# A change to a kernel

A Trainium2 kernel in raw Bass. Each change is traced through the code before it is run; then its result is given, and at the end why.

## The inputs

From the reference program:

~~~python
D_MODEL = 1024
BATCH = 1
SEQ = 512
DEPTH = 1
GRID_W = 64
CTX_LEN = 256
NORM_EPS = 1e-6
N_MOD = 6
NA_HEADS = 16
NA_HEAD_DIM = 64
NA_WIDTH = NA_HEADS * NA_HEAD_DIM
NA_KH = 8
NA_KW = 16
ROPE_BASE = 10000.0
SSD_WIDTH = 2 * D_MODEL
SSD_HEAD_DIM = 64
SSD_HEADS = SSD_WIDTH // SSD_HEAD_DIM
SSD_GROUPS = 4
SSD_STATE = 128
SSD_CONV = 5
SSD_CHUNK = 128
SSD_XBC = SSD_WIDTH + 2 * SSD_GROUPS * SSD_STATE
N_EXPERTS = 16
EXPERT_FF = 2048
EC_CAPACITY_FACTOR = 2
IN_COLS = 3 * NA_WIDTH + SSD_WIDTH + SSD_XBC + 2 * SSD_HEADS + 2 * D_MODEL
RW_HEADS = 8
RW_HEAD_DIM = 64
RW_DIM = RW_HEADS * RW_HEAD_DIM
W_LORA = 64
A_LORA = 64
G_LORA = 128
GN_EPS = 64e-5
MLA_HEADS = 8
QK_NOPE = 64
QK_ROPE = 32
V_HEAD = 64
Q_LORA = 384
KV_LORA = 256
ROPE_THETA = 10000.0
Q_BLOCK = 128
N_GROUPS = 4
EXPERTS_PER_GROUP = 8
N_EXPERTS_2 = N_GROUPS * EXPERTS_PER_GROUP
TOP_K = 2
D_EXPERT = 256
EXPERT_BLOCK = 256
RW_COLS = 3 * RW_DIM + W_LORA + A_LORA + G_LORA
GATE_COLS = 2 * D_MODEL
def setup_inputs(seed=0):
    out = dict(first_inputs(seed))
    for name, value in second_inputs(seed + 1).items():
        if name != "x":
            out[name + "_2"] = value
    return out
def setup_inputs(seed=0):
    import zlib
    import numpy as np
    out = dict(_drawn_inputs(seed))
    spreads = {}
    factors = {'norm_post_ffn': 3.226,
     'na_rpb': 6.68,
     'rw_w_up_2': 30.433,
     'rw_k_k_2': 20.048,
     'rw_k_a_2': 12.867,
     'rw_gn_w_2': 20.608,
     'rw_gn_b_2': 23.609,
     'mla_g_qa_2': 4.077,
     'mla_g_kva_2': 4.847,
     'moe_b_group_2': 17.904,
     'moe_b_router_2': 19.22,
     'final_norm_g_2': 7.696,
     'ffn_norm_g_2': 5.316}
    for name, (base, spread) in spreads.items():
        noise = np.random.default_rng([zlib.crc32(name.encode()), seed]).standard_normal(out[name].shape)
        drawn = base * np.exp(spread * noise) if base else spread * noise
        out[name] = jnp.asarray(drawn.astype(out[name].dtype))
    for name, factor in factors.items():
        out[name] = (out[name] * factor).astype(out[name].dtype)
    return out
~~~

## The kernel

This version passes the check below. Parts that the changes do not touch are left out, as marked.

~~~python
from contextlib import ExitStack, nullcontext
import numpy as np
import concourse.bass as bass
from concourse import mybir
P = 128
D = 1024
KD = D // P
L = 512
LT = L // P
CTX = 256
CT_TILES = CTX // P
EPS = 1e-6
# ... lines 13 to 22 left out
WIN_W = 16
# ... lines 24 to 73 left out
    half = HD // 4
# ... lines 75 to 121 left out
    at, out = 0, {}
# ... lines 123 to 128 left out
class Steps:
    def __init__(self, eng, sem, start=0):
        self.eng, self.sem, self.start, self.n = eng, sem, start, 0
    def __call__(self, ins):
        self.n += 1
        ins.then_inc(self.sem, 1)
        self.eng.wait_ge(self.sem, self.start + self.n)
class Kernel:
    def __init__(self, nc, dram):
        self.nc, self.dram = nc, dram
        self.offsets, self.n_constants = constant_offsets()
        self.loaded = {}
        self.just_cleared = set()
# ... lines 142 to 153 left out
    first, last = CONST_GROUPS[group]
# ... lines 155 to 157 left out
    for name, (at_col, n) in k.offsets.items():
# ... lines 159 to 164 left out
    ctx = ExitStack()
# ... lines 166 to 170 left out
    def sb(name, shape, dt=F32):
        return ctx.enter_context(k.nc.sbuf_tensor(f"{label}_{name}", shape, dt))
    def ps(name, shape):
        return ctx.enter_context(k.nc.psum_tensor(f"{label}_{name}", shape, F32))
    def sem(name):
        sems.append(k.semaphore(f"{label}_{name}"))
        return sems[-1]
    return ctx, sb, ps, sem
def load(k, label, moves):
    ctx, sb, ps, sem = stage(k, label)
    with ctx:
        moved = sem("moved")
        block = ctx.enter_context(k.nc.Block(no_gpsimd_drain=True))
        @block.sync
        def _(sp):
            for dst, src in moves:
                sp.dma_start(dst, src).then_inc(moved, 16)
            sp.wait_ge(moved, 16 * len(moves))
class Residual:
    def __init__(self, k, name):
        self.k, self.name = k, name
        self.scope = ExitStack()
        self.tile = self.scope.enter_context(k.nc.sbuf_tensor(name, [P, LT, D], F32, side="right"))
        self.loaded = k.semaphore(f"{name}_loaded")
    def start_load(self, src):
        ctx, sb, ps, sem = stage(self.k, f"{self.name}_load")
# ... lines 197 to 199 left out
            def _(sp):
                sp.dma_start(self.tile[:, :, :], rows_view(src)).then_inc(self.loaded, 16)
# ... lines 202 to 207 left out
    for _ in range(n):
        pe.matmul(bank[:, 0:P], k.const("ones"), k.const("ident"), start=True, stop=True)
class RowNorm:
    def __init__(self, k, x, xT, scale_cols=None, branch=None, gain_cols=None, xn=None, rstd=None, x_loaded=None):
        self.k, self.x, self.xT, self.scale = k, x, xT, scale_cols
        self.branch, self.gain, self.rstd, self.x_loaded = branch, gain_cols, rstd, x_loaded
        self.xn = branch if branch is not None else xn
        self.by_tokens = scale_cols is None
# ... lines 216 to 226 left out
        self.act_step, self.dve_step, self.diag_ready, self.spread_ready, self.branch_root, self.added, self.root, self.row_ready = (
            sem(n) for n in ("act_step", "norm_step", "diag_ready", "spread_ready", "branch_root", "added", "root", "row_ready"))
# ... lines 229 to 236 left out
        link = Steps(act, self.act_step)
# ... lines 238 to 259 left out
        link = Steps(dve, self.dve_step)
# ... lines 261 to 298 left out
    def turn(self, pe, after=None):
# ... lines 300 to 322 left out
def transpose_rows(k, label, x, nt, nf, xT, scale=None, raw_gate=None):
    nc = k.nc
    ctx, sb, ps, sem = stage(k, label)
# ... lines 326 to 328 left out
        block = ctx.enter_context(nc.Block(no_gpsimd_drain=True))
        if raw_gate is not None:
            @block.scalar
            def _(act):
                for m in range(0, KD, 2):
                    act.activation(raw_gate[:, m:m + 2, :], raw_gate[:, m:m + 2, :], ACT.Sigmoid).then_inc(gate_ready, 1)
                act.wait_ge(gate_ready, KD // 2)
        @block.tensor
        def _(pe):
            for j in range(nf):
                if j >= 4:
                    pe.wait_ge(tile_free, j - 3)
                for t in range(nt):
                    last = pe.transpose(pt[:, j % 4, t * P:(t + 1) * P], x[:, t, j * P:(j + 1) * P], k.const("ident"))
                last.then_inc(tile_ready, 1)
# ... lines 344 to 352 left out
def at(t, i):
    return t[:, bass.ds(i, 1), :].rearrange("p a n -> p (a n)")
class WeightsAhead:
    def __init__(self, k, scope, name, side="left", first=None):
# ... lines 357 to 360 left out
        self.tiles = [own[:, 0], own[:, 1]] if first is None else [first]
        for b in range(2):
            sems.append(k.semaphore(f"{name}_loaded{b}"))
        self.loaded, self.count, self.pending = sems, 0, None
    def place_second(self, scope):
        self.tiles.append(scope.enter_context(self.k.nc.sbuf_tensor(self.name, [P, KD * 512], F32)))
    def buffer(self, b, kt, width):
        return self.tiles[b][:, 0:kt * width].rearrange("p (k n) -> p k n", n=width)
    def load_first(self, sp, b, w, kt, width):
        source = w.rearrange("(k p) n -> p k n", p=P)[:, :, b * width:(b + 1) * width]
        sp.dma_start(self.buffer(b, kt, width), source).then_inc(self.loaded[b], 16)
        self.pending = (kt, width)
    def start(self, w, kt, width):
        ctx, sb, ps, sem = stage(self.k, f"{self.name}_start")
# ... lines 375 to 377 left out
            def _(sp):
                for b in range(2):
                    self.load_first(sp, b, w, kt, width)
def project(k, label, w, kt, width, n_chunks, groups, evacuate=None, engine="vector", link_steps=0, buffers=(), ahead=None, then=None, first=None, side=None, also=None):
    nc = k.nc
    ctx, sb, ps, sem = stage(k, label)
    with ctx:
        if ahead is None:
            tile = sb("wt", [P, 2, kt, width])
# ... lines 387 to 391 left out
        assert coming in (None, (kt, width))
        acc = ps("acc", [P, 4, 512])
        extra = [sb(n, s) for n, s in buffers]
# ... lines 395 to 397 left out
        product_ready, product_taken = sem("product_ready"), sem("product_taken")
        out_step = sem("out_step")
        block = ctx.enter_context(nc.Block(no_gpsimd_drain=True))
        w_view = w.rearrange("(k p) n -> p k n", p=P)
        pairs = n_chunks // 2
        per = len(groups(wt[0], 0))
        assert n_chunks % 2 == 0 and 2 * per % 4 == 0
        @block.sync
        def _(sp):
# ... lines 407 to 411 left out
            if pairs > 1:
                with sp.Fori(1, pairs) as i:
                    for b in range(2):
                        sp.wait_ge(product_ready, (2 * i + (b - 1)) * per)
                        sp.dma_start(wt[b], w_view[:, :, bass.ds((2 * i + b) * width, width)]).then_inc(loaded[b], 16)
            if then is not None:
                for b in range(2):
                    sp.wait_ge(product_ready, (n_chunks - 1 + b) * per)
# ... lines 420 to 422 left out
            def _(act):
                side.load(act)
        @block.tensor
        def _(pe):
            with (pe.Fori(0, pairs) if side is None else nullcontext(0)) as i:
                for b in range(2):
                    pe.wait_ge(loaded[b], 16 * i + (before + 16))
                    for g, (stat, mov, rows, cols, _) in enumerate(groups(wt[b], 2 * i + b)):
                        bank = (b * per + g) % 4
                        pe.wait_ge(product_taken, (2 * i + b) * per + (g + 1))
                        for j in range(kt):
                            last = pe.matmul(acc[0:rows, bank, 0:cols], stat(j), mov(j), start=(j == 0), stop=(j == kt - 1))
                        last.then_inc(product_ready, 1)
# ... lines 436 to 439 left out
        def take(eng):
            eng.sem_inc(product_taken, 4)
            if first is not None:
                first(eng)
            with (eng.Fori(0, pairs) if side is None else nullcontext(0)) as i:
                link = Steps(eng, out_step, i * (2 * per * link_steps))
                for b in range(2):
                    for g, (_, _, rows, cols, place) in enumerate(groups(wt[b], 2 * i + b)):
                        eng.wait_ge(product_ready, (2 * i + b) * per + (g + 1))
                        product = acc[0:rows, (b * per + g) % 4, 0:cols]
# ... lines 450 to 458 left out
                assert link.n == 2 * per * link_steps
            if side is not None:
                side.finish(eng)
        if engine == "vector":
            block.vector(take)
        else:
            block.scalar(take)
    if ahead is not None:
# ... lines 467 to 472 stand in the diff
ADA_FIRST = 4
ADA_CHUNKS = 6 * D // ADA
def ada_weights(k, n):
    return k.dram["w_ada"][0].rearrange("(k p) n -> p k n", p=P)[:, :, n * ADA:(n + 1) * ADA]
def ada_product(pe, place, cs, wt):
    for j in range(KD):
        for q in range(4):
            last = pe.matmul(place[q * 32:(q + 1) * 32, 0:P], cs[:, j, :], wt[:, j, q * P:(q + 1) * P], start=(j == 0), stop=(j == KD - 1))
# ... lines 481 to 483 left out
def opening(k, x_in, sets, cs, x, c, hT, hT_tiled, hcT, constants, chunks, later, ahead, w_first):
    nc = k.nc
    vec, taps, mod, scales, gains, gnorm = k.first
    ctx, sb, ps, sem = stage(k, "open")
    with ctx:
# ... lines 489 to 493 left out
        acc, pt, xf, cf = ps("acc", [P, 512]), ps("pt", [P, 512]), ps("xf", [P, 4, 512]), ps("cf", [P, 2, 512])
# ... lines 495 to 499 left out
        product_ready, spread_ready, flipped, mod_ready, scaled, dve_step = (
            sem(n) for n in ("product_ready", "spread_ready", "flipped", "mod_ready", "scaled", "dve_step"))
        xf_ready, xf_taken, tiled_taken, cf_ready, cf_taken = (sem(n) for n in ("xf_ready", "xf_taken", "tiled_taken", "cf_ready", "cf_taken"))
        block = ctx.enter_context(nc.Block(no_gpsimd_drain=True))
# ... lines 504 to 507 left out
        def _(sp):
            sp.dma_start(*constants).then_inc(const_loaded, 16)
            for i, (vectors, cols) in enumerate(sets):
                a = 0
                for v in vectors:
                    sp.dma_start(rows[a:a + v.shape[0], i, :], v).then_inc(rows_loaded[i], 16)
# ... lines 514 to 518 left out
            for dst, src, loaded in later:
                sp.dma_start(dst, src).then_inc(loaded, 16)
        @block.gpsimd
        def _(pool):
            pool.memset(cs[:, :, :], 0.0).then_inc(cleared, 1)
# ... lines 524 to 606 left out
    def __init__(self, k, cs, wt):
        self.k, self.cs, self.wt = k, cs, wt
        self.mod, self.vec, self.scales, self.gains = k.first[2], k.first[0], k.first[3], k.first[4]
        self.steps = ADA_CHUNKS - ADA_FIRST
    def place(self, sb, ps, sem):
        self.spread = sb("spread", [P, P])
        self.acc, self.pt = ps("ada_acc", [P, 512]), ps("ada_pt", [P, 512])
        self.chunk_loaded = [sem("chunk_loaded0"), sem("chunk_loaded1")]
        self.product_ready, self.spread_ready, self.flipped, self.mod_ready, self.mod_step = (
            sem(n) for n in ("ada_product", "spread_ready", "ada_flipped", "mod_ready", "mod_step"))
# ... lines 617 to 640 left out
        link = Steps(dve, self.mod_step)
# ... lines 642 to 650 left out
    S = WIN_W // 2
    grid = x.rearrange("p (r c) -> p r c", c=GRID_W)
    place = tiled.rearrange("p (t n) -> p t n", n=P)[:, tiles]
# ... lines 654 to 659 left out
def row_tiles(x):
    return x.rearrange("p (r i c) -> p r i c", i=LT, c=WIN_W)
def rope_evacuation(k, cos, sin, to_tiles):
    half = HD // 4
# ... lines 664 to 678 left out
    ctx, sb, ps, sem = stage(k, "na")
    units = [(pair, i) for pair in range(HEADS // 2) for i in range(LT)]
# ... lines 681 to 692 left out
        scored, topped, exped, normed, flipped, flip_taken, valued, taken, dve_step = (
            sem(x) for x in ("scored", "topped", "exped", "normed", "flipped", "flip_taken", "valued", "taken", "dve_step"))
        block = ctx.enter_context(nc.Block(no_gpsimd_drain=True))
# ... lines 696 to 703 left out
            def tile(x, heads, s):
                return x[:, heads, s].rearrange("p h (r c) -> p h r c", c=WIN_W)
# ... lines 706 to 831 left out
    def __init__(self, k):
        self.k, self.scope, self.slots = k, ExitStack(), []
        self.loaded = [k.semaphore(f"conv_loaded{n}") for n in range(CONV_SLOTS)]
        self.early = ExitStack()
    def place(self, scope, name, n, side):
        tile = scope.enter_context(self.k.nc.sbuf_tensor(name, [P, n, KD, CONV_CHUNK * P], F32, side=side))
        self.slots += [tile[:, i] for i in range(n)]
# ... lines 839 to 843 left out
        ctx, sb, ps, sem = stage(self.k, f"conv_start{chunks.start}")
# ... lines 845 to 847 left out
            def _(sp):
                for dst, src, loaded in moves:
                    sp.dma_start(dst, src).then_inc(loaded, 16)
                for c in chunks:
                    self.load(sp, c)
# ... lines 853 to 861 left out
    ctx, sb, ps, sem = stage(k, "conv")
# ... lines 863 to 870 left out
        prod, sums = flip[:, 1, :], (flip[:, 0, :], flip_c[:, 0, :], flip_c[:, 1, :])
# ... lines 872 to 876 left out
        product_ready, step, exp_in, exp_out, ln_in, a_ready, sums_ready, decays_ready = (
            sem(x) for x in ("product_ready", "step", "exp_in", "exp_out", "ln_in", "a_ready", "sums_ready", "decays_ready"))
# ... lines 879 to 888 left out
        block = ctx.enter_context(nc.Block(no_gpsimd_drain=True))
# ... lines 890 to 1187 left out
    ctx, sb, ps, sem = stage(k, "ssd")
    GW = HG * 64
    units = []
# ... lines 1191 to 1209 left out
        off_ready, off_taken, diag_ready, diag_taken, y_done, dve_step = (
            sem(x) for x in ("off_ready", "off_taken", "diag_ready", "diag_taken", "y_done", "dve_step"))
        block = ctx.enter_context(nc.Block(no_gpsimd_drain=True))
        def tile(u):
            return u[2] if u[0] else LT + u[2]
# ... lines 1215 to 1320 left out
def z_gate_norm(k, hT, w_z, ahead, y, xs, skip, skip_loaded, gnorm, yT, w_next):
    nc = k.nc
    ctx, sb, ps, sem = stage(k, "z")
    GW = SSD_W // SSD_G
    pieces = [(g, t) for g in range(SSD_G) for t in range(LT)]
    with ctx:
# ... lines 1327 to 1329 left out
        acc, flip = ps("acc", [P, 4, 512]), ps("flip", [P, 2, 512])
        loaded = [(ahead.loaded[b], ahead.count) for b in range(2)]
        product_ready, product_taken, skipped_ready, gated, squared, root_ready = (
            sem(x) for x in ("product_ready", "product_taken", "skipped_ready", "gated", "squared", "root_ready"))
        normed, flipped, flip_taken, dve_step = (sem(x) for x in ("normed", "flipped", "flip_taken", "dve_step"))
        block = ctx.enter_context(nc.Block(no_gpsimd_drain=True))
# ... lines 1336 to 1380 left out
        def _(act):
# ... lines 1382 to 1390 left out
            for i in range(len(pieces)):
                act.wait_ge(product_ready, i + 1)
                if i >= 4:
                    act.wait_ge(gated, i - 3)
                act.activation(zt[:, i % 4, :], acc[:, i % 4, :], ACT.Silu).then_inc(product_taken, 1)
# ... lines 1396 to 1399 left out
        def _(dve):
            link = Steps(dve, dve_step)
            def gate(i):
# ... lines 1403 to 1423 left out
            for i in range(len(pieces) - 5, len(pieces)):
                scaled(i)
                take(i - 2)
            for i in range(len(pieces) - 2, len(pieces)):
# ... lines 1428 to 1444 stand in the diff
    width = branch_width(feats)
    per = width // P
    def groups(wt, c):
        return [(lambda j, m=m: wt[:, j, m * P:(m + 1) * P], lambda j: inT[:, j, :], P, L, at(uT, per * c + m)) for m in range(per)]
    def merge(dve, link, product, place, c, g, extra):
        s = place if gate is None else at(gate, per * c + g)
        if from_tiles:
# ... lines 1452 to 1457 left out
def project_rows_onto(k, label, w, kt, xT, residual, n_chunks, ahead, also=None):
# ... lines 1459 to 1466 left out
    project(k, label, w, kt, 512, n_chunks, groups, add, ahead=ahead, first=wait_loaded, also=also)
def project_rows(k, label, w, kt, xT, out, n_chunks, width=512, ahead=None, then=None, also=None):
    def groups(wt, c):
        return [(lambda j, t=t: xT[:, j, t * P:(t + 1) * P], lambda j: wt[:, j, :], P, width, out[:, t, bass.ds(c * width, width)])
                for t in range(LT)]
    project(k, label, w, kt, width, n_chunks, groups, ahead=ahead, then=then, also=also)
class GateTiles:
    def __init__(self, k, weights, loaded, hT, place):
        self.k, self.weights, self.loaded, self.hT, self.place = k, weights, loaded, hT, place
        self.issued = self.taken_tiles = 0
    def enter(self, ps, sem):
        self.acc = ps("gate_acc", [P, 2, 512])
        self.ready, self.taken = sem("gate_ready"), sem("gate_taken")
        assert self.issued == KD * self.taken_tiles
        self.first = self.taken_tiles
    def advance(self, pe, n):
        while self.issued < n:
            m, j = self.issued // KD, self.issued % KD
            local = m - self.first
            if j == 0:
                if m % 4 == 0:
                    pe.wait_ge(*self.loaded[m // 4])
                if local >= 2:
                    pe.wait_ge(self.taken, local - 1)
# ... lines 1491 to 1495 left out
    def take(self, eng, raw=False):
# ... lines 1497 to 1505 left out
def first_mixer(k, x_in, dump=None):
# ... lines 1507 to 1517 left out
    def tile(scope, name, shape):
        return scope.enter_context(nc.sbuf_tensor(name, shape, F32))
    with ExitStack() as outer:
        uT = tile(outer, "uT", [P, KD, L])
        conv_weights = ConvWeights(k)
        with ExitStack() as mid:
            hT = tile(mid, "hT", [P, KD, L])
            hcT = tile(mid, "hcT", [P, KD, CTX])
            tiled_scope = ExitStack()
            hT_tiled = tiled_scope.enter_context(nc.sbuf_tensor("hT_tiled", [P, KD, L], F32, side="right"))
# ... lines 1528 to 1530 left out
            with ExitStack() as s:
                mask_move = place_constants(k, s, "na")
                base = tile(s, "na_base", [P, HEADS, 2, P])
                mask_loaded, rope_loaded, base_loaded = (k.semaphore(f"{n}_loaded") for n in ("na_mask", "na_rope", "na_base"))
                kc, vc = tile(s, "kc", [P, KD, CTX]), tile(s, "vc", [P, CT_TILES, D])
                q, key, v = tile(s, "q", [P, KD, L]), tile(s, "key", [P, KD, L]), tile(s, "v", [P, LT, D])
                w_q, w_k, w_v = (w_in[:, a:a + D] for a in (COL_Q, COL_K, COL_V))
                with ExitStack() as s2:
# ... lines 1539 to 1557 left out
                    project(k, "p_kc", w_k, KD, 512, 2, cols_of(hcT, CTX, kc), ahead=ahead, then=(w_v, KD, 512))
                    project(k, "p_vc", w_v, KD, 512, 2,
                            lambda wt, c: [(lambda j, t=t: hcT[:, j, t * P:(t + 1) * P], lambda j: wt[:, j, :], P, 512,
                                            vc[:, t, bass.ds(c * 512, 512)]) for t in range(CT_TILES)], ahead=ahead, then=(w_q, KD, 512))
                    project(k, "p_q", w_q, KD, 512, 2, cols_of(hT, L, q), rope_evacuation(k, "na_cos_q", "na_sin_q", True), link_steps=3,
# ... lines 1563 to 1571 stand in the diff
                    ahead = WeightsAhead(k, s2, "ahead_na")
                    ahead.start(w_gate, KD, 512)
                    neighbourhood_attention(k, q, key, kc, v, vc, base, (mask_loaded, base_loaded))
                    early = conv_weights.early
                    w_dt, bias_dt, a_log = (early.enter_context(nc.sbuf_tensor(n, s, F32, side="right")) for n, s in (
                        ("w_dt", [P, KD, 64]), ("bias_dt", [P, 64]), ("a_log", [P, 64])))
                    steps_loaded = k.semaphore("steps_loaded")
                    steps_moves = [(w_dt[:, :, :], w_in[:, COL_DT:COL_DT + 64].rearrange("(k p) n -> p k n", p=P), steps_loaded)]
                    for i, d in enumerate(("fwd", "bwd")):
                        for place, name in ((bias_dt, "ssd_dt_bias_"), (a_log, "ssd_a_log_")):
# ... lines 1582 to 1588 stand in the diff
                y = tile(s, "y", [P, LT, SSD_W])
                xsc, skip = tile(s, "xsc", [P, CT_TILES, SSD_W]), tile(s, "skip", [P, SSD_H])
                skip_loaded = k.semaphore("skip_loaded")
                ahead = WeightsAhead(k, s, "ahead_ssd", first=xsc[:, :, :].rearrange("p a n -> p (a n)"))
                w_z, w_gate = w_in[:, COL_Z:COL_Z + SSD_W], w_in[:, COL_GSSD:COL_GSSD + D]
                with ExitStack() as s1:
                    dt, a = tile(s1, "dt", [P, N_SEG, 64]), tile(s1, "a", [P, N_SEG, 64])
# ... lines 1596 to 1611 left out
                    ssd_scan(k, xs, xsc, bcT[:, 4:8, :], b_rows, bc_rows, dec, mix_rows, y, z_loads)
                dump("y", y)
                ahead.place_second(s)
                yT = tile(s, "yT", [P, SSD_W // P, L])
                z_gate_norm(k, hT, w_z, ahead, y, xs, skip, skip_loaded, gnorm, yT, (w_gate, KD, 512))
                k.clear([skip_loaded])
# ... lines 1618 to 1627 stand in the diff
EC_Q = D * EC_FF // P // PIECE
EC_S = EC_FF * D // P // PIECE
EC_SLOTS = 8
class ExpertRing:
    def __init__(self, k, scope, label, slots, order, source):
        sems = [k.semaphore(f"{label}_loaded{r}") for r in range(slots)]
        scope.callback(lambda: k.clear(sems))
        self.k, self.label, self.loaded, self.slots, self.order, self.source = k, label, sems, slots, order, source
        self.tile = scope.enter_context(k.nc.sbuf_tensor(f"{label}_ring", [P, slots, PIECE], F32))
        self.index = {job: n for n, job in enumerate(order)}
# ... lines 1638 to 1641 left out
        place, loaded, _ = self.view(*self.order[n])
# ... lines 1643 to 1661 left out
HM_HEAD = HM_SLOTS - 2
# ... lines 1663 to 1667 left out
class RoundsRing:
    def __init__(self, k, scope, last):
# ... lines 1670 to 1681 left out
    def complete(self, scope):
        self.places[HM_HEAD] = scope.enter_context(self.k.nc.sbuf_tensor("hm_ring_late", [P, PIECE], F32))[:, :]
        self.rows = scope.enter_context(self.k.nc.sbuf_tensor("hm_again_rows", [P, 2 * LT], mybir.dt.uint32))
    def load_first(self, sp, slots):
        for n in slots:
            sp.dma_start(*second_weights(self.k, self.places[n], *self.order[n])).then_inc(self.first_loaded[n], 16)
    def enter(self, sem):
        self.loaded, self.again = ([sem(f"{what}{n}") for n in range(HM_SLOTS)] for what in ("loaded", "again"))
# ... lines 1690 to 1697 left out
        for place, rows, expert in parts:
# ... lines 1699 to 1702 left out
            link(dve.tensor_scalar(self.rows[:, i * LT:(i + 1) * LT], self.k.const("tokens"), float(L + i * L + beyond), None, ALU.add))
# ... lines 1704 to 1713 left out
def stream_experts(k, ring, x, rstd, rank, gate, scale_cols, shift_cols, out):
    nc = k.nc
    ctx, sb, ps, sem = stage(k, "ec")
    FT = EC_FF // P
    BANKS = EC_FF // 512
# ... lines 1719 to 1725 left out
        wide, acc, piece = ps("wide", [P, BANKS, 512]), ps("acc", [P, 2, 512]), ps("piece", [P, 2, 512])
# ... lines 1727 to 1976 left out
        def _(sp):
            sp.dma_start(w, w_source).then_inc(router_loaded, 16)
            for n in range(ring.slots):
                ring.load(sp, n)
# ... lines 1981 to 2023 left out
        def _(act):
            norm.act_rows(act)
            act.wait_ge(exp_in, 1)
            act.activation(aff[:, :, :], aff[:, :, :], ACT.Exp).then_inc(exp_out, 1)
# ... lines 2028 to 2056 left out
    def tile(scope, name, shape):
        return scope.enter_context(nc.sbuf_tensor(name, shape, F32))
# ... lines 2059 to 2156 left out
        def _(pe):
            gates.advance(pe, 6 * KD)
        @block.scalar
        def _(act):
            for _ in range(3):
                gates.take(act)
# ... lines 2163 to 2260 left out
        def _(pe):
            for n, (p, t) in enumerate(jobs):
                if n >= 4:
                    pe.wait_ge(taken[n % 2], n // 2 - 1)
                for i, src in enumerate((Q, R, K, B)):
                    last = pe.transpose(bank[:, n % 4, i * P:(i + 1) * P], src[:, t, p * P:(p + 1) * P], k.const("ident"))
                last.then_inc(flipped, 1)
        @block.vector
        def _(dve):
            for n, (p, t) in enumerate(jobs):
                if n % 2 == 0:
                    dve.wait_ge(flipped, n + 1)
                    dve.tensor_copy(T4[:, p, t].rearrange("p i n -> p (i n)"), bank[:, n % 4, :]).then_inc(taken[0], 1)
        @block.scalar
        def _(act):
            for n, (p, t) in enumerate(jobs):
                if n % 2:
                    act.wait_ge(flipped, n + 1)
                    act.activation(T4[:, p, t].rearrange("p i n -> p (i n)"), bank[:, n % 4, :], ACT.Copy).then_inc(taken[1], 1)
# ... lines 2280 to 2313 left out
        def flat(x):
            return x.rearrange("p a n -> p (a n)")
# ... lines 2316 to 2555 left out
        def _(pool):
            for t in range(LT):
                v = z[:, t, 2 * RW_D:3 * RW_D]
                pool.tensor_tensor(heads(v), heads(v), spread(bonus, t), ALU.mult).then_inc(bonus_ready, 1)
# ... lines 2560 to 2648 left out
            def merge(m):
                dve.wait_ge(product_ready, m + 1)
                dve.tensor_tensor(uT[:, m, :], acc[:, m % 4, :], uT[:, m, :], ALU.mult).then_inc(product_taken, 1)
# ... lines 2652 to 2743 left out
        def _(pool):
            for h in range(MLA_H):
                pool.tensor_copy(kT[MLA_NOPE:MLA_QK, h, :], krT[MLA_NOPE:MLA_QK, :]).then_inc(kr_ready, 1)
            pool.wait_ge(kr_ready, MLA_H)
# ... lines 2748 to 2852 left out
        def _(sp):
            for b in range(2):
                sp.wait_ge(gates.ready, 4 * (b + 1))
                then(sp, b)
# ... lines 2857 to 2900 left out
def latent_attention(k, hT, y, uT, o, down, positions, ahead, w_gate, gate, w_next):
    nc = k.nc
    vec2 = k.second
    def tile(scope, name, shape):
        return scope.enter_context(nc.sbuf_tensor(name, shape, F32))
# ... lines 2906 to 2941 left out
        def _(act):
            norm.act_rows(act)
        @block.tensor
        def _(pe):
            norm.turn(pe)
        @block.vector
        def _(dve):
            norm.dve_rows(dve)
def second_mixer(k, x_in, dump=None):
# ... lines 2951 to 2954 left out
    def tile(scope, name, shape):
        return scope.enter_context(nc.sbuf_tensor(name, shape, F32))
# ... lines 2957 to 2959 left out
    w_rkv = w_in[:, 0:3 * RW_D]
    n_down = MLA_Q + MLA_KV + MLA_ROPE
    w_down = w_in[:, COL_MQ:COL_MQ + n_down]
    uT = tile(k.second_scope, "u2T", [P, KD, L])
    with ExitStack() as mid:
        hT, y = tile(mid, "h2mT", [P, KD, L]), tile(mid, "rw_y", [P, LT, RW_D])
        mla_const = place_constants(k, mid, "mla")
        pos_i = mid.enter_context(nc.sbuf_tensor("mla_pos", [P, LT], I32))
        with ExitStack() as s:
# ... lines 2969 to 2972 left out
            def right(scope, name, shape):
                return scope.enter_context(nc.sbuf_tensor(name, shape, F32, side="right"))
            lora_loaded, rows_loaded, const_loaded = (k.semaphore(f"rw_{n}_loaded") for n in ("lora", "rows", "const"))
            gate_loaded = [k.semaphore(f"rw_gate_loaded{b}") for b in range(2)]
            with ExitStack() as sl:
                lora = [tile(sl, "lora_w", [P, KD, 256])] + [tile(sl, n, [P, RW_D]) for n in ("lora_up", "lora_g_up", "lora_w0", "lora_a0")]
                with ExitStack() as s1:
# ... lines 2980 to 2986 left out
                    def early_loads(sp):
# ... lines 2988 to 2995 left out
                        for dst, name in zip(k_rows[0:2], ("rw_k_k_2", "rw_k_a_2")):
                            sp.dma_start(dst[:, :], k.dram[name][0:1, :].to_broadcast([P, RW_D])).then_inc(rows_loaded, 16)
                        sp.dma_start(k_rows[2][:, :], k.dram["rw_r_k_2"].rearrange("a h d -> a (h d)").to_broadcast([P, RW_D])).then_inc(rows_loaded, 16)
                        sp.dma_start(*const_move).then_inc(const_loaded, 16)
                        for b in range(2):
# ... lines 3001 to 3007 stand in the diff
                rw_lora(k, hT, vec2[:, W2_MU + 12:W2_MU + 14], (lora, lora_loaded, 16 * 6), gates, lw, a, g)
            rw_shift(k, z, mu, gates)
            with ExitStack() as s1:
                Q, R, K_, B = (tile(s1, n, [P, LT, RW_D]) for n in ("rw_Q", "rw_R", "rw_K", "rw_B"))
                D_next = tile(s1, "rw_D", [P, RW_PAIRS, RW_CH])
# ... lines 3013 to 3027 left out
                def late_loads(sp):
# ... lines 3029 to 3031 left out
                    for dst, name in zip(norm_rows, ("rw_gn_w_2", "rw_gn_b_2")):
                        sp.dma_start(dst[:, :], k.dram[name][0:1, :].to_broadcast([P, RW_D])).then_inc(norm_loaded, 16)
# ... lines 3034 to 3044 left out
        with ExitStack() as s:
            o, gate = tile(s, "mla_o", [P, LT, MLA_H * 64]), tile(s, "mla_gate", [P, KD, L])
# ... lines 3047 to 3053 left out
    project_rows_onto(k, "p_out2", k.dram["w_out_2"][0], KD, uT, k.residual, 2, ahead,
                      also=lambda sp: k.rounds_ring.load_first(sp, range(HM_HEAD)))
    late.close()
    low.close()
def route_experts(k, norm, scale, constants, ring, rank, place, first, share, rounds, xn_rows, ordered):
# ... lines 3059 to 3061 left out
    with ctx:
# ... lines 3063 to 3073 left out
        score, count = ps("score", [P, 512]), ps("count", [P, 512])
# ... lines 3075 to 3091 left out
        def _(pool):
            pool.wait_ge(loaded, 64)
            pool.tensor_tensor(scaled[:, :, :], w[:, :, :], scale.unsqueeze(2).to_broadcast([P, KD, N]), ALU.mult).then_inc(scaled_ready, 1)
# ... lines 3095 to 3114 left out
        def _(act):
            norm.act_rows(act)
            act.wait_ge(exp_in, 1)
            act.activation(prob[:, :, :], prob[:, :, :], ACT.Exp).then_inc(exp_out, 1)
            act.wait_ge(gap_in, 1)
            act.activation(share[:, 1, :], share[:, 1, :], ACT.Exp).then_inc(gap_out, 1)
# ... lines 3121 to 3208 left out
        def _(sp):
            for n in range(HM_SLOTS, len(ring.order)):
                kind, u, _ = ring.order[n - HM_SLOTS]
                sp.wait_ge({"gu": gu_done, "down": down_done}[kind], u + 1)
                ring.load(sp, n)
# ... lines 3214 to 3404 left out
        def _(sp):
            sp.dma_start(gain[:, :], k.dram["final_norm_g_2"].unsqueeze(0).to_broadcast([P, D])).then_inc(loaded, 16)
            for t in range(LT):
                sp.wait_ge(row_ready, t + 1)
                sp.dma_start(out_rows[:, t, :], y[:, t, :]).then_inc(stored, 16)
            sp.wait_ge(stored, 16 * LT)
        @block.scalar
        def _(act):
            link = Steps(act, act_step)
            act.preload_act_table(ACT.Sqrt)
            for t in range(LT):
                link(act.activation(square[:, :], x[:, t, :], ACT.Square, accum_out=ss[:, t:t + 1]))
                act.activation(rstd[:, t:t + 1], ss[:, t:t + 1], ACT.Sqrt, scale=1.0 / D, bias=k.const("eps")).then_inc(root_ready, 1)
# ... lines 3418 to 3429 left out
    def tile(scope, name, shape, dt=F32):
        return scope.enter_context(nc.sbuf_tensor(name, shape, dt))
# ... lines 3432 to 3456 left out
    def tile(scope, name, shape):
        return scope.enter_context(nc.sbuf_tensor(name, shape, F32))
# ... lines 3459 to 3487 left out
~~~

## The check

Each version is built for the chip and then run in the instruction-level simulator with its race detector on. The run must end, and the outputs must be finite and agree with the reference within bounds. A version can fail by a data race, a semaphore race, a deadlock, NaN or inf, wrong values, a read of memory that it has not written, or a refusal by the build. The simulator fills memory that was never written with NaN and refuses most reads of bytes that still belong to an earlier tile.

## Change 1, to the kernel above

~~~diff
--- before.py
+++ after.py
@@ -467,6 +467,171 @@
         ahead.count += 16 * pairs
         if then is None:
             ahead.pending = None
+class HalfSums:
+    def __init__(self, x, kt, sums):
+        h, n = kt // 2, x.shape[2] // 2
+        self.x11, self.x12, self.x21, self.x22 = (x[:, b * h:(b + 1) * h, t * n:(t + 1) * n] for t in range(2) for b in range(2))
+        self.both, self.less, self.gap, self.rest = (sums[:, i * h * n:(i + 1) * h * n].rearrange("p (k n) -> p k n", n=n) for i in range(4))
+    def make(self, eng, made, start=0):
+        for n, (dst, a, b, op) in enumerate(((self.both, self.x21, self.x22, ALU.add), (self.less, self.both, self.x11, ALU.subtract),
+                                             (self.gap, self.x11, self.x21, ALU.subtract), (self.rest, self.x12, self.less, ALU.subtract))):
+            if n in (1, 3):
+                eng.wait_ge(made, start + n)
+            eng.tensor_tensor(dst, a, b, op).then_inc(made, 1)
+PRODUCTS = 14
+PRODUCT_BANKS = 6
+def halved_project(k, label, w, kt, width, n_chunks, x, sums, extra, out, by_tokens, ahead, then=None, also=None, squash=False, merge=None):
+    nc = k.nc
+    ctx, sb, ps, sem = stage(k, label)
+    units = n_chunks // 2
+    half = kt // 2
+    with ctx:
+        wt = [ahead.buffer(b, kt, width) for b in range(2)]
+        loaded, before, coming = ahead.loaded, ahead.count, ahead.pending
+        assert coming in (None, (kt, width)) and n_chunks % 2 == 0
+        acc = ps("acc", [P, PRODUCT_BANKS, 512])
+        X = HalfSums(x, kt, sums)
+        gap, turned = (extra[:, i * half * width:(i + 1) * half * width].rearrange("p (k n) -> p k n", n=width) for i in range(2))
+        product_ready, copied, added, made, folded = (sem(n) for n in ("product_ready", "copied", "added", "made", "folded"))
+        pool_step, dve_step, pool_merged, dve_merged = (sem(n) for n in ("pool_step", "dve_step", "pool_merged", "dve_merged"))
+        block = ctx.enter_context(nc.Block(no_gpsimd_drain=True))
+        w_view = w.rearrange("(k p) n -> p k n", p=P)
+        w11, w21, w12, w22 = wt[0][:, 0:half], wt[0][:, half:kt], wt[1][:, 0:half], wt[1][:, half:kt]
+        per = width // P // 2
+        def place(u, t, n, i):
+            c = 2 * u + n
+            if by_tokens:
+                return out[:, 2 * t + i, c * width:(c + 1) * width]
+            m = c * 2 * per + i * per
+            return out[:, m:m + per, t * 256:(t + 1) * 256]
+        def product_of(u, n):
+            bank = acc[:, (PRODUCTS * u + n) % PRODUCT_BANKS]
+            return bank[:, 0:width] if by_tokens else bank[:, 0:per * 256].rearrange("p (m n) -> p m n", n=256)
+        @block.sync
+        def _(sp):
+            if also is not None:
+                also(sp)
+            if coming is None:
+                for b in range(2):
+                    sp.dma_start(wt[b], w_view[:, :, b * width:(b + 1) * width]).then_inc(loaded[b], 16)
+            for u in range(units):
+                for b in range(2):
+                    if u + 1 < units or then is not None:
+                        if b == 0:
+                            sp.wait_ge(folded, 4 * (u + 1))
+                        else:
+                            sp.wait_ge(product_ready, PRODUCTS * u + 12)
+                    if u + 1 < units:
+                        c = 2 * (u + 1) + b
+                        sp.dma_start(wt[b], w_view[:, :, c * width:(c + 1) * width]).then_inc(loaded[b], 16)
+                    elif then is not None:
+                        ahead.load_first(sp, b, *then)
+        @block.gpsimd
+        def _(pool):
+            X.make(pool, made)
+            if merge is not None:
+                link = Steps(pool, pool_step)
+                for u in range(units):
+                    for count, t, c, i in ((1, 0, 0, 0), (2, 0, 0, 1), (7, 1, 1, 0), (9, 1, 1, 1), (11, 0, 1, 0), (12, 0, 1, 1)):
+                        pool.wait_ge(added, PRODUCTS * u + count)
+                        merge(pool, link, pool_merged, t, (2 * u + c) * 2 * per + i * per, per)
+                pool.wait_ge(pool_merged, 6 * per * units)
+        @block.tensor
+        def _(pe):
+            def taken(q):
+                u, n = q // PRODUCTS, q % PRODUCTS
+                if n < 2:
+                    pe.wait_ge(copied, 2 * u + n + 1)
+                else:
+                    pe.wait_ge(added, PRODUCTS * u + (8 + 2 * (n - 8) if n in (8, 9) else n - 1 if n < 8 else n + 1))
+            def product(u, n, a, b):
+                for i in range(2):
+                    q = PRODUCTS * u + 2 * n + i
+                    if q >= PRODUCT_BANKS:
+                        taken(q - PRODUCT_BANKS)
+                    bank = acc[:, q % PRODUCT_BANKS]
+                    for m in [None] if by_tokens else range(per):
+                        for j in range(half):
+                            if by_tokens:
+                                dst, stat, mov = bank[:, 0:width], a[:, j, i * P:(i + 1) * P], b[:, j, :]
+                            else:
+                                at_col = (i * per + m) * P
+                                dst, stat, mov = bank[:, m * 256:(m + 1) * 256], b[:, j, at_col:at_col + P], a[:, j, :]
+                            last = pe.matmul(dst, stat, mov, start=(j == 0), stop=(j == half - 1))
+                    last.then_inc(product_ready, 1)
+            for u in range(units):
+                pe.wait_ge(loaded[0], before + 16 * (u + 1))
+                product(u, 0, X.x11, w11)
+                product(u, 1, X.x12, w21)
+                pe.wait_ge(made, 2)
+                pe.wait_ge(folded, 4 * u + 3)
+                product(u, 2, X.less, turned)
+                product(u, 3, X.both, w12)
+                pe.wait_ge(made, 3)
+                product(u, 4, X.gap, gap)
+                pe.wait_ge(made, 4)
+                product(u, 5, X.rest, w22)
+                pe.wait_ge(folded, 4 * u + 4)
+                product(u, 6, X.x22, gap)
+        @block.scalar
+        def _(act):
+            for u in range(units):
+                for i in range(2):
+                    act.wait_ge(product_ready, PRODUCTS * u + 1 + i)
+                    act.activation(place(u, 1, 0, i), product_of(u, i), ACT.Copy).then_inc(copied, 1)
+                if squash:
+                    for count, t, c, i in ((1, 0, 0, 0), (2, 0, 0, 1), (7, 1, 1, 0), (9, 1, 1, 1), (11, 0, 1, 0), (12, 0, 1, 1), (13, 1, 0, 0), (14, 1, 0, 1)):
+                        act.wait_ge(added, PRODUCTS * u + count)
+                        act.activation(place(u, t, c, i), place(u, t, c, i), ACT.Sigmoid)
+        @block.vector
+        def _(dve):
+            link = Steps(dve, dve_step)
+            for u in range(units):
+                dve.wait_ge(loaded[0], before + 16 * (u + 1))
+                dve.wait_ge(loaded[1], before + 16 * (u + 1))
+                if u:
+                    dve.wait_ge(product_ready, PRODUCTS * u)
+                dve.tensor_tensor(gap, w22, w12, ALU.subtract).then_inc(folded, 1)
+                dve.wait_ge(folded, 4 * u + 1)
+                dve.tensor_tensor(w12, w12, w11, ALU.subtract).then_inc(folded, 1)
+                dve.wait_ge(folded, 4 * u + 2)
+                dve.tensor_tensor(turned, w22, w12, ALU.subtract).then_inc(folded, 1)
+                done = PRODUCTS * u
+                for i in range(2):
+                    dve.wait_ge(product_ready, done + 3 + i)
+                    dve.wait_ge(copied, 2 * u + 1 + i)
+                    dve.tensor_tensor(place(u, 0, 0, i), place(u, 1, 0, i), product_of(u, 2 + i), ALU.add).then_inc(added, 1)
+                for i in range(2):
+                    dve.wait_ge(product_ready, done + 5 + i)
+                    dve.wait_ge(added, done + 1 + i)
+                    dve.tensor_tensor(place(u, 1, 0, i), place(u, 1, 0, i), product_of(u, 4 + i), ALU.add).then_inc(added, 1)
+                for i in range(2):
+                    dve.wait_ge(product_ready, done + 7 + i)
+                    dve.wait_ge(added, done + 3 + i)
+                    dve.tensor_tensor(place(u, 0, 1, i), place(u, 1, 0, i), product_of(u, 6 + i), ALU.add).then_inc(added, 1)
+                for i in range(2):
+                    dve.wait_ge(product_ready, done + 9 + i)
+                    dve.wait_ge(added, done + 5 + i)
+                    dve.tensor_tensor(place(u, 1, 1, i), place(u, 0, 1, i), product_of(u, 8 + i), ALU.add).then_inc(added, 1)
+                    dve.tensor_tensor(place(u, 1, 0, i), place(u, 1, 0, i), product_of(u, 8 + i), ALU.add).then_inc(added, 1)
+                dve.wait_ge(folded, 4 * u + 3)
+                dve.tensor_tensor(gap, w21, turned, ALU.subtract).then_inc(folded, 1)
+                for i in range(2):
+                    dve.wait_ge(product_ready, done + 11 + i)
+                    dve.wait_ge(added, done + 7 + 2 * i)
+                    dve.tensor_tensor(place(u, 0, 1, i), place(u, 0, 1, i), product_of(u, 10 + i), ALU.add).then_inc(added, 1)
+                for i in range(2):
+                    dve.wait_ge(product_ready, done + 13 + i)
+                    dve.wait_ge(added, done + 8 + 2 * i)
+                    dve.tensor_tensor(place(u, 1, 0, i), place(u, 1, 0, i), product_of(u, 12 + i), ALU.add).then_inc(added, 1)
+                    if merge is not None:
+                        dve.wait_ge(added, done + 13 + i)
+                        merge(dve, link, dve_merged, 1, 2 * u * 2 * per + i * per, per)
+    ahead.count += 16 * units
+    if then is None:
+        ahead.pending = None
+def flat(x):
+    return x[:, :, :].rearrange("p a n -> p (a n)")
 V_BADA, V_PREMIX, V_POSTMIX, V_PREFFN, V_POSTFFN, V_C, V_CCTX, V_CONVB = 0, 48, 56, 64, 72, 80, 88, 96
 SH1, SC1, GA1, SH2, SC2, GA2 = (KD * i for i in range(6))
 ADA = 512
@@ -1428,17 +1593,26 @@
                 take(i)
             dve.wait_ge(flip_taken, len(pieces))
     ahead.count += 16 * (SSD_G // 2)
-def gated_branch(k, label, w_gate, hT, w, feats, inT, uT, add, ahead, then=None, from_tiles=False):
+def gated_branch(k, label, w_gate, hT, w, feats, inT, uT, add, ahead, spaces, then=None, from_tiles=False):
     nc = k.nc
+    gate_sums, gate_extra, sums, extra, product = spaces
     with ExitStack() as outer:
         gate = outer.enter_context(nc.sbuf_tensor(f"{label}_gate", [P, KD, L], F32))
-        def gate_groups(wt, c):
-            return [(lambda j, m=m: wt[:, j, m * P:(m + 1) * P], lambda j: hT[:, j, :], P, L, at(gate, 4 * c + m)) for m in range(4)]
-        def sigmoid(act, link, product, place, c, g, extra):
-            return act.activation(place, product, ACT.Sigmoid)
         width = branch_width(feats)
-        project(k, label + "_g", w_gate, KD, 512, 2, gate_groups, sigmoid, engine="scalar", ahead=ahead, then=(w, feats, width))
-        branch(k, label, w, feats, inT, uT, gate, add, ahead, then, from_tiles)
+        halved_project(k, label + "_g", w_gate, KD, 512, 2, hT, gate_sums, gate_extra, gate, False, ahead, then=(w, feats, width), squash=True)
+        def merge(eng, link, merged, t, m, n):
+            tokens = slice(t * L // 2, (t + 1) * L // 2)
+            for i in range(m, m + n):
+                p, s, u = product[:, i, tokens], gate[:, i], uT[:, i]
+                if from_tiles:
+                    tiles = slice(t * LT // 2, (t + 1) * LT // 2)
+                    eng.tensor_tensor(row_tiles(u)[:, :, tiles], p.rearrange("p (i r c) -> p r i c", i=LT // 2, c=WIN_W), row_tiles(s)[:, :, tiles], ALU.mult).then_inc(merged, 1)
+                elif add:
+                    link(eng.tensor_tensor(p, p, s[:, tokens], ALU.mult))
+                    eng.tensor_tensor(u[:, tokens], u[:, tokens], p, ALU.add).then_inc(merged, 1)
+                else:
+                    eng.tensor_tensor(u[:, tokens], p, s[:, tokens], ALU.mult).then_inc(merged, 1)
+        halved_project(k, label + "_b", w, feats, width, D // width, inT, sums, extra, product, False, ahead, then=then, merge=merge)
 def branch_width(feats):
     return min(512, KD * 512 // feats)
 def branch(k, label, w, feats, inT, uT, gate, add, ahead, then=None, from_tiles=False):
@@ -1563,9 +1737,9 @@
                             buffers=(("same", [P, 2, L]), ("other", [P, 2, L])), ahead=ahead, then=(w_k, KD, 512), first=wait_rope, side=late)
                     project(k, "p_k", w_k, KD, 512, 2, cols_of(hT_tiled, L, key), rope_evacuation(k, "na_cos_k", "na_sin_k", False), link_steps=3,
                             buffers=(("same", [P, 2, L]), ("other", [P, 2, L])), ahead=ahead, then=(w_v, KD, 512), also=order_columns)
-                    project(k, "p_v", w_v, KD, 512, 2,
-                            lambda wt, c: [(lambda j, t=t: hT_tiled[:, j, t * P:(t + 1) * P], lambda j: wt[:, j, :], P, 512,
-                                            v[:, t, bass.ds(c * 512, 512)]) for t in range(LT)], ahead=ahead)
+                    with ExitStack() as s3:
+                        extra = tile(s3, "v_extra", [P, KD * 512])
+                        halved_project(k, "p_v", w_v, KD, 512, 2, hT_tiled, flat(uT), extra, v, True, ahead)
                     tiled_scope.close()
                 with ExitStack() as s2:
                     w_gate = w_in[:, COL_GNA:COL_GNA + D]
@@ -1582,7 +1756,9 @@
                             steps_moves.append((place[:, 32 * i:32 * i + 32], k.dram[name + d][0:1, :].to_broadcast([P, 32]), steps_loaded))
                     conv_weights.place(early, "conv_early", CONV_SLOTS // 2, "right")
                     conv_weights.start(range(CONV_SLOTS // 2), steps_moves)
-                    gated_branch(k, "na_br", w_gate, hT, k.dram["w_branch_na"][0], KD, q, uT, add=False, ahead=ahead, from_tiles=True)
+                    gated_branch(k, "na_br", w_gate, hT, k.dram["w_branch_na"][0], KD, q, uT, add=False, ahead=ahead,
+                                 spaces=(flat(uT), flat(v), flat(key), flat(v), base[:, :, :, :].rearrange("p h b n -> p (h b n)").rearrange("p (m n) -> p m n", n=L)),
+                                 from_tiles=True)
                 k.clear([mask_loaded, rope_loaded, base_loaded, columns_stored, ordered_loaded])
             with ExitStack() as s:
                 xs = tile(s, "xs", [P, LT, SSD_W])
@@ -1618,10 +1794,12 @@
                 k.residual = Residual(k, "x1")
                 k.residual.start_load(x_in)
                 gated_branch(k, "ssd_br", w_gate, hT, k.dram["w_branch_ssd"][0], SSD_W // P, yT, uT, add=True, ahead=ahead,
+                             spaces=(flat(xs)[:, 0:KD * L], flat(xs)[:, KD * L:2 * KD * L], flat(xs), flat(y)[:, 0:KD * L],
+                                     flat(y)[:, KD * L:2 * KD * L].rearrange("p (m n) -> p m n", n=L)),
                              then=(k.dram["w_out"][0], KD, 512))
                 dump("uT", uT)
                 k.branch = k.branch_scope.enter_context(nc.sbuf_tensor("branch", [P, LT, D], F32, side="right"))
-                project_rows(k, "p_out", k.dram["w_out"][0], KD, uT, k.branch, 2, ahead=ahead)
+                halved_project(k, "p_out", k.dram["w_out"][0], KD, 512, 2, uT, flat(hT), flat(y)[:, 0:KD * 512], k.branch, True, ahead)
 SLOTS = 64
 PIECE = 4096
 EC_PAIRS = EC_E // 2
@@ -3001,7 +3179,8 @@
                             source = w_gate_rw.rearrange("(k p) n -> p k n", p=P)[:, :, b * 512:(b + 1) * 512]
                             sp.dma_start(gate_w[:, b], source).then_inc(gate_loaded[b], 16)
                         sp.wait_ge(rows_loaded, 64)
-                    project_rows(k, "p_rkv", w_rkv, KD, hT, z, 4, 384, ahead=ahead, also=early_loads)
+                    sums, extra = tile(s1, "rkv_sums", [P, KD * L]), tile(s1, "rkv_extra", [P, KD * 384])
+                    halved_project(k, "p_rkv", w_rkv, KD, 384, 4, hT, sums, extra, z, True, ahead, also=early_loads)
                 late = ExitStack()
                 lw, a = right(late, "rw_lw", [P, LT, RW_D]), right(late, "rw_a", [P, LT, RW_D])
                 gates = GateTiles(k, [gate_w[:, b] for b in range(2)], [(gate_loaded[b], 16) for b in range(2)], hT, uT)
~~~

### Trace

1. Hunks in order.
   - The first adds `HalfSums`, `halved_project` and `flat`. They use 6 PSUM banks (`acc`), a `sums` and an `extra` SBUF area, nine semaphores, and GpSimd work.
   - The second rewrites `gated_branch` with `spaces` and a split `merge`.
   - The third puts `p_v` on the new routine, with sums in `uT` and a new 16 KiB `v_extra`.
   - The fourth gives the NA branch spaces in `uT`, `v`, `key`, `base`.
   - The fifth gives the SSD branch spaces in `xs`, `y`, and gives `p_out` `hT`, `y`.
   - The sixth puts `p_rkv` on the new routine with 16 + 12 KiB of new tiles.

2. Algebra. The generator order is t outer, b inner, so x11, x12, x21, x22 are (tokens 0, k half 0), (0, 1), (1, 0), (1, 1). Pool makes both=x21+x22, less=both-x11, gap=x11-x21, rest=x12-less. DVE makes gap=w22-w12, w12'=w12-w11, turned=w22-w12', and later gap=w21-turned. Let A=x11w11, B=x12w21, C=less·turned, D=both·w12', E=gap·gap, F=rest·w22, G=x22(w21-turned).
   - place(0,0)=A+B, the direct sum.
   - place(1,0)=A+C+E+G, place(0,1)=A+C+D+F, place(1,1)=A+C+D+E.
   - C expands to (x21+x22-x11)(w22-w12+w11). Adding A and D gives x21w12+x22w12 plus (x21+x22-x11)(w22-w12) plus x11w12. Adding E=(x11-x21)(w22-w12) leaves x21w12+x22w22, which is right. Place(0,1) and place(1,0) are the other two Winograd sums, with G's sign carried by w21-turned. The values are right.

3. Do the slots fit? With kt=8, each half sum is 4·256=1024 columns, four make 4096=KD·L. With kt=16 they are 2048 each, 8192, and `flat(xs)` is 4·2048=8192. Extra for kt=16, width 256 is 2·8·256=4096, equal to `flat(y)[:, 0:KD * L]`. For 384 it is 2·4·384=3072=KD·384. `base` is 16·2·128=4096, which views as [8, 512].

4. PSUM. Width 512 gives per=2, so a bank holds two 256-column groups, one closed before the next `start`. The later start clears the bits of the bank, not the data, as the Trainium skill's PSUM page says, and nothing accumulates there afterwards. Width 256 uses 256 columns; tokens use 512 or 384. Six banks are below eight.

5. Is a bank refilled before its readers end? q=6 waits copied 1, q=7 copied 2. q=8 is `taken(2)`, added 1. q=12 is `taken(6)`, added 5. q=14 is `taken(8)`: 8+0=8, the second of the two reads of product 8. q=15 gives 10. For n=10..13 the value n+1 is 11..14. DVE increments `added` 2+2+2+4+2+2=14 times. All formulae agree.

6. Can it lock? DVE's fourth fold needs product_ready 10. PE emits products 0 to 9 after folded 3, made 3 and added 2, none of which needs the fourth fold. PE then runs 10 and 11 and waits folded 4. SP's b=0 reload waits folded 4(u+1), b=1 waits product 12, both reachable. In unit 1 DVE waits product_ready 14, and PE's products 12 and 13 need, beyond the folded 4 just named, only added 6. No cycle.

7. Weight hazards. The b=0 reload overwrites w11 and w21: PE's readers are products 0 to 3, finished before the fourth fold, and DVE's last reader is that fold. The b=1 reload overwrites w12, w22: product 11 is the last PE reader, covered by `PRODUCTS * u + 12`; DVE's readers precede folded 3. `gap` is overwritten after `product_ready` done+10, so product 4 has finished. In the next unit `gap` and `turned` wait `product_ready, PRODUCTS * u`. No gap in ordering here.

8. Output hazards on DVE. place(0,0) and place(1,0) first wait `copied`. Reads of place(1,0,i) wait added 3+i, then its next update follows `added, done + 5 + i`. place(0,1,i) is updated after `done + 7 + 2 * i`, which covers the read made for place(1,1,i). The last update of place(1,0,i) waits 8+2i. Every same-engine dependency here has a completion wait.

9. Sigmoid and merge counts. (0,0,i) at 1 and 2, (1,1,i) at 7 and 9, (0,1,i) at 11 and 12, (1,0,i) at 13 and 14: each is the final write, with no later DVE read. Pool merges six, DVE merges t=1,c=0 after its own wait on added. m for DVE is `2 * u * 2 * per + i * per`, equal to pool's formula with c=0. Pool ends on `6 * per * units`; per=2, units=1 gives 12, and per=1, units=2 gives 12, matching six calls of per each.

10. Pool without a merge: the block has `no_gpsimd_drain`. Do its last writes finish before the block ends? PE waits `made` 4, so yes. The increments are also over before the semaphores are cleared. Inside `make`, `less` waits 1 and `rest` waits 3, so the cross-instruction reads are held. All pool operands are SBUF, as GpSimd requires.

11. Tile-order merge. p is 256 tokens viewed as (i=2, r=8, c=16) reordered to r i c; `row_tiles(u)[:, :, tiles]` is [P, 8, 2, 16] too. t=0 takes windows 0 and 1, t=1 takes 2 and 3. Pool and DVE touch disjoint bytes of the same `uT` row, interleaved in 32-column runs; no overlap.

12. Weight counters. units equals the former pairs, `ahead.count += 16 * units` is after the loads, and pending passes (16, 256) from gate to branch and (8, 512) to `p_out`. Asserts hold.

13. Aliasing. In the NA branch, the gate product uses `uT` as sums before the branch writes `uT`, in separate blocks. `key`, `v` and `base` are past attention; q stays as input. In the SSD branch `xs` and `y` are consumed into `yT`; the `ahead` buffers are in `xsc` and the second tile, neither shared. During the branch, sums fill all of `xs`, extra is y's first half, product its second. `p_out` reads `uT`, sums in `hT`, which no printed later line reads. In `p_v`, `uT` has no printed earlier content; the lines 1539 to 1557 that set up `order_columns` are left out, so a use of `uT` there cannot be judged.

14. Space. `v_extra` adds 16 KiB where the neighbouring blocks `p_q` and `p_k` hold 8 KiB of `same` and `other`, a net growth of 8 KiB at most. `p_rkv` adds 28 KiB. Known tiles there are u2T 16, h2mT 16, rw_y 8, z 24, lora 16, gate_w 32, ahead at most 32, rows 6: 150, and 178 with the new ones. The remaining tiles are unseen, so the total cannot be formed; this is a residual risk for a refusal.

15. Precision. All sums are fp32; a single level of the scheme enlarges rounding a few times. The values feed routing further on, where a near tie could flip, a small risk.

16. Weighing: no fault was found in order, counts, shapes or algebra. The riskiest new access is the overwrite of `gap` while product 4 may read it, closed by `dve.wait_ge(product_ready, done + 9 + i)` at i=1. The forecast is a pass, with space at `p_rkv` as the main doubt.

Verdict before the run: it passes the check (chance of passing: 80 in 100).

### Result

The version passed the check.

## Why change 1 passed

A near version failed with a data race:

~~~text
RaceCondition: Single-core race (core 0)
WRITE(conv_late) without proper synchronization with prior op READ(na_br_gate) which is Pool instruction #46, but this WRITE is only synchronized with Pool instructions through #44. The current op is SDMA packets on HWDGE queue of SP (qSPDynamicHW) engines 0,1,2,3,4,5,6,7,8,9,10,11,12,13,14,15 (#47 on engine 0).
Prior Instruction I-3440 :  PL TensorTensor out=[dt.float32@uT_set+512:[[4096, 128], [64, 8], [1, 32]]] in=[dt.float32@na_base_set+512:[[4096, 128], [16, 8], [128, 2], [1, 16]], dt.float32@na_br_gate_set+512:[[4096, 128], [64, 8], [1, 32]]] op=AluOpType.mult 
[cut]
~~~

From that version to this one (the hunks that bear on the fault; one other is left out):

~~~diff
--- before.py
+++ after.py
@@ -494,5 +494,5 @@
         gap, turned = (extra[:, i * half * width:(i + 1) * half * width].rearrange("p (k n) -> p k n", n=width) for i in range(2))
         product_ready, copied, added, made, folded = (sem(n) for n in ("product_ready", "copied", "added", "made", "folded"))
-        pool_step, dve_step = sem("pool_step"), sem("dve_step")
+        pool_step, dve_step, pool_merged, dve_merged = (sem(n) for n in ("pool_step", "dve_step", "pool_merged", "dve_merged"))
         block = ctx.enter_context(nc.Block(no_gpsimd_drain=True))
         w_view = w.rearrange("(k p) n -> p k n", p=P)
@@ -535,5 +535,6 @@
                     for count, t, c, i in ((1, 0, 0, 0), (2, 0, 0, 1), (7, 1, 1, 0), (9, 1, 1, 1), (11, 0, 1, 0), (12, 0, 1, 1)):
                         pool.wait_ge(added, PRODUCTS * u + count)
-                        merge(pool, link, t, (2 * u + c) * 2 * per + i * per, per)
+                        merge(pool, link, pool_merged, t, (2 * u + c) * 2 * per + i * per, per)
+                pool.wait_ge(pool_merged, 6 * per * units)
         @block.tensor
         def _(pe):
@@ -1600,5 +1601,5 @@
         width = branch_width(feats)
         halved_project(k, label + "_g", w_gate, KD, 512, 2, hT, gate_sums, gate_extra, gate, False, ahead, then=(w, feats, width), squash=True)
-        def merge(eng, link, t, m, n):
+        def merge(eng, link, merged, t, m, n):
             tokens = slice(t * L // 2, (t + 1) * L // 2)
             for i in range(m, m + n):
@@ -1606,10 +1607,10 @@
                 if from_tiles:
                     tiles = slice(t * LT // 2, (t + 1) * LT // 2)
-                    eng.tensor_tensor(row_tiles(u)[:, :, tiles], p.rearrange("p (i r c) -> p r i c", i=LT // 2, c=WIN_W), row_tiles(s)[:, :, tiles], ALU.mult)
+                    eng.tensor_tensor(row_tiles(u)[:, :, tiles], p.rearrange("p (i r c) -> p r i c", i=LT // 2, c=WIN_W), row_tiles(s)[:, :, tiles], ALU.mult).then_inc(merged, 1)
                 elif add:
                     link(eng.tensor_tensor(p, p, s[:, tokens], ALU.mult))
-                    eng.tensor_tensor(u[:, tokens], u[:, tokens], p, ALU.add)
+                    eng.tensor_tensor(u[:, tokens], u[:, tokens], p, ALU.add).then_inc(merged, 1)
                 else:
-                    eng.tensor_tensor(u[:, tokens], p, s[:, tokens], ALU.mult)
+                    eng.tensor_tensor(u[:, tokens], p, s[:, tokens], ALU.mult).then_inc(merged, 1)
         halved_project(k, label + "_b", w, feats, width, D // width, inT, sums, extra, product, False, ahead, then=then, merge=merge)
 def branch_width(feats):
~~~

The easiest place to break is Pool's work at the end of the NA branch block. In `merge`, Pool reads `gate` and `product` and writes `uT`. After `gated_branch` returns, the `gate` scope closes and its bytes can be reused. The block is built with `no_gpsimd_drain=True`, so Pool's merges need a completion wait, on Pool or on another engine, or an explicit drain. The code supplies the wait: each final `tensor_tensor` carries `.then_inc(merged, 1)`, and Pool ends on `pool.wait_ge(pool_merged, 6 * per * units)`, which is 12 for per=2, units=1 and for per=1, units=2. No fewer completions can meet it.

The near version had neither. Its message names the pair: a Pool read of `na_br_gate` at +512 (instruction #46) and the DMA write of `conv_late`, ordered with Pool only through #44. Offset 512 with `uT` at +512 is row m=1 of the token half t=0, so it is the second merge instruction, not a last one. #44 is likely the fourth `X.make` instruction, the last Pool work that another engine waited for (`pe.wait_ge(made, 4)`); by that reading none of the merges was ordered.

The deciding rule is that a block built with `no_gpsimd_drain=True` does not itself make a Pool instruction's completion known: it takes a completion wait that covers the instruction, or a drain. The GPSIMD page says completion gates whatever waits on the instruction's semaphore; the message shows the checker demands the order across a scope's end.

On a chip. No chip run of this version is shown, and a pass in the simulator leaves that open.

The trace in hindsight. The forecast was right. Step 9 counted the wait that decides it ("Pool ends on `6 * per * units`", 12 both ways), but did not say that it protects the released gate; step 10 tied `no_gpsimd_drain` only to the case without a merge, and the last step ranked `gap` as riskiest.
Step 2 is false in "plus x11w12": A+C+D is (x21+x22)w12 + (x21+x22-x11)(w22-w12), with no such extra term; its final x21w12+x22w22 is right.
Step 13 left the use of `uT` in the left-out lines open, and step 14's sum of 150 and 178 rested on left-out sizes. The pass settles both doubts for the build and simulator, and step 15's routing doubt for the tested inputs.

To carry over. When work moves to GpSimd in a block built with `no_gpsimd_drain=True`, check that Pool's last reads and writes are covered by a completion count that is waited for in full, or by an explicit drain, before the scope of any tile they touch closes.
